# A change to a kernel

A Trainium2 kernel in raw Bass. Each change is traced through the code before it is run; then its result is given, and at the end why.

## The inputs

From the reference program:

~~~python
D_MODEL = 1024
BATCH = 1
SEQ = 256
DEPTH = 2
HEAD_DIM = 64
BRANCH_WIDTH = D_MODEL
N_BRANCH = 3
SSM_INNER = BRANCH_WIDTH
SSM_HEAD_DIM = 64
SSM_HEADS = SSM_INNER // SSM_HEAD_DIM
SSM_GROUPS = 4
SSM_HEADS_PER_GROUP = SSM_HEADS // SSM_GROUPS
SSM_STATE = 128
SSM_CONV_DIM = SSM_INNER + 2 * SSM_GROUPS * SSM_STATE
CONV_WIDTH = 4
SSD_CHUNK = 128
SWA_HEADS = BRANCH_WIDTH // HEAD_DIM
SWA_KV_HEADS = 4
SWA_GROUP = SWA_HEADS // SWA_KV_HEADS
SWA_WINDOW = 128
SWA_BLOCK = 128
FOX_HEADS = BRANCH_WIDTH // HEAD_DIM
FOX_BLOCK = 128
ROPE_THETA = 10000.0
NORM_EPS = 1e-6
IN_SIZES = (SSM_CONV_DIM, SSM_INNER, SSM_HEADS,
            SWA_HEADS * HEAD_DIM, SWA_KV_HEADS * HEAD_DIM, SWA_KV_HEADS * HEAD_DIM, BRANCH_WIDTH,
            FOX_HEADS * HEAD_DIM, FOX_HEADS * HEAD_DIM, FOX_HEADS * HEAD_DIM, FOX_HEADS, BRANCH_WIDTH,
            N_BRANCH * D_MODEL)
N_IN = sum(IN_SIZES)
DEPTH_2 = 1
MEM_LEN = 256
SSM_WIDTH = 512
SSM_GROUP = 16
SSM_STATE_2 = 64
def setup_inputs(seed=0):
    out = dict(first_inputs(seed))
    for name, value in second_inputs(seed + 1).items():
        if name != "x":
            out[name + "_2"] = value
    return out
def setup_inputs(seed=0):
    import zlib
    import numpy as np
    out = dict(_drawn_inputs(seed))
    spreads = {}
    factors = {'sinks': 3.731,
     'g_mem_2': 8.0,
     'lam_re_2': 64.0,
     'log_dt_2': 173.504,
     'c_im_2': 28.816,
     'g_q_2': 26.126,
     'g_k_2': 35.378,
     'g_qm_2': 6.594,
     'g_km_2': 7.961,
     'b_group_2': 52.976,
     'b_expert_2': 36.951,
     'lam_im_2': 8.0,
     'b_re_2': 8.0,
     'b_im_2': 8.0,
     'c_re_2': 8.0,
     'w_glu_2': 4.385,
     'g_ffn_2': 6.909}
    for name, (base, spread) in spreads.items():
        noise = np.random.default_rng([zlib.crc32(name.encode()), seed]).standard_normal(out[name].shape)
        drawn = base * np.exp(spread * noise) if base else spread * noise
        out[name] = __import__('jax').numpy.asarray(drawn.astype(out[name].dtype))
    for name, factor in factors.items():
        out[name] = (out[name] * factor).astype(out[name].dtype)
    return out
~~~

## The kernel

This version passes the check below. Parts that the changes do not touch are left out, as marked.

~~~python
from contextlib import ExitStack
from dataclasses import dataclass
import numpy as np
import concourse.bass as bass
from concourse import mybir
F32 = mybir.dt.float32
F32R = mybir.dt.float32r
BF16 = mybir.dt.bfloat16
I32 = mybir.dt.int32
ALU = mybir.AluOpType
ACT = mybir.ActivationFunctionType
AX = mybir.AxisListType.X
ADD, SUB, MUL, MAX, MIN = ALU.add, ALU.subtract, ALU.mult, ALU.max, ALU.min
# ... lines 14 to 23 left out
LAYERS = 2
AHEAD = 3
PK = 2
CH = 512
# ... lines 28 to 63 left out
    for _ in range(head):
# ... lines 65 to 71 left out
    for _ in main:
        pass
def run(steps):
    for _ in steps:
# ... lines 76 to 79 left out
        for _ in range(pieces):
            next(main)
    for _ in main:
        pass
def idle(n):
    for _ in range(n):
# ... lines 86 to 88 left out
class Awaited:
    def __init__(self):
        self.n = {}
    def __call__(self, sem, by=1):
        self.n[sem.name] = self.n.get(sem.name, 0) + by
        return self.n[sem.name]
class Own:
    def __init__(self, engine, sem):
        self.engine, self.sem, self.n = engine, sem, {}
        self.last = None
    def did(self, inst, sem=None, value=None):
        sem = self.sem if sem is None else sem
        if value is None:
            value = self.n.get(sem.name, 0) + 1
        self.n[sem.name] = value
        inst.then_inc(sem, 1)
        self.last = (sem, value)
    def prev(self):
        sem, value = self.last
        self.engine.wait_ge(sem, value)
# ... lines 109 to 128 left out
class Chunk:
# ... lines 130 to 136 left out
    scale: object = None
    bias: object = None
# ... lines 139 to 145 left out
def build(nc, d, out):
    ctx = ExitStack()
    with ctx:
# ... lines 149 to 157 left out
        in_ident, in_consts, in_cols, in_rows, in_mem, in_pos = (sem("in_" + n) for n in ("ident", "consts", "cols", "rows", "mem", "pos"))
# ... lines 159 to 161 left out
        in_bias = [sem(f"in_bias{i}") for i in range(2)]
        in_gates, gates_stored = sem("in_gate_bias"), sem("gate_bias_stored")
        in_b, in_c = ([sem(f"in_{n}{i}") for i in range(2)] for n in ("b_quarter", "c_quarter"))
        w_hi, w_lo, w_used, bias_used = sem("w_hi_made"), sem("w_lo_made"), sem("w_used"), sem("bias_used")
# ... lines 166 to 168 left out
        squares_summed, rs_guess, tanh_made, half_made, gates_hi, cum_made, exp_abs, a_made, sink_exp, ya_squared, exp_soft, trig_made, dt5_made, rad_made, gelu_tanh, glu_tanh, gate_silu, wheel_trig = (
            sem(n) for n in ("squares_summed", "rs_guess", "tanh_made", "half_made", "gates_hi_made", "cum_made", "exp_abs", "a_made", "sink_exp", "ya_squared", "exp_soft",
                             "trig_made", "dt5_made", "rad_made", "gelu_tanh", "glu_tanh", "gate_silu", "wheel_trig"))
        var_made, abs_made, max_made, sink_sum, conv_made, ya_made, soft_in, angle_made, rad_in, gelu_in, scaled_made = (
            sem(n) for n in ("var_made", "abs_made", "max_made", "sink_sum", "conv_made", "ya_made", "soft_in", "angle_made", "rad_in", "gelu_in", "scaled_made"))
# ... lines 174 to 186 left out
        consts = sb("consts", 1280)
        small_cols = sb("small_cols", d["cols"].shape[1])
# ... lines 189 to 195 left out
        bias_rows = [sb(f"bias{i}", CH) for i in range(2)]
# ... lines 197 to 207 left out
        ident, upto, ones_gt = consts[:, 0:128], consts[:, 128:256], consts[:, 256:512]
        ones, above = consts[:, 256:384], consts[:, 384:512]
        causal01 = consts[:, 128:256]
# ... lines 211 to 215 left out
        cosT, sinT = tok(consts[:, 896:960]), tok(consts[:, 960:1024])
# ... lines 217 to 223 left out
        def stat(n):
            a = small[:, at[0]:at[0] + n]
            at[0] += n
            if at[0] > 1888:
                raise ValueError("statistics area is full")
            return a
        nrm = (stat(2 * T), stat(T), stat(T), stat(T))
        row_r, row_q, row_h, row_inv = (stat(T) for _ in range(4))
        at[0] += -at[0] % 8
        inv_at = at[0]
        stat(3 * T)
        inv_halves = over_tile("inv_halves", 3 * T, "small", inv_at)[:, :]
        dt, adt, z_a, q_a, z_f, q_f = (tok(stat(32)) for _ in range(6))
        lf2 = tok(stat(T * 64))
        lf = lf2[:, :, 0:16]
        narrow = tok(stat(T * NARROW))
        dtr, fr_ = narrow[:, :, 0:16], narrow[:, :, 16:32]
        na, decs = stat(16), stat(32)
        ss8, r8, tmp8 = stat(8), stat(8), stat(8)
        att = {n: (stat(T * h), stat(T * h)) for n, h in (("b", HEADS), ("c", HEADS), ("dsa", 8), ("mem", 4))}
        es_b = stat(T * HEADS)
        ang, sn2, cs2, tmp2, n2 = (stat(64) for _ in range(5))
        sn3, cs3 = tok(sn2), tok(cs2)
        dt5, rad, th, thn, tht, c5, s5, nr, ni, fr5, fi5, den = (stat(ST) for _ in range(12))
        wc, ws = [c5] + [stat(ST) for _ in range(7)], [s5] + [stat(ST) for _ in range(7)]
        at[0] += -at[0] % 8
        inverse = over_tile("inverse", S, "small", at[0])[0:3, :]
        head_stats, mem_stats = ([stat(T * n) for _ in range(3)] for n in (9, 8))
        wi_all, top8 = stat(4 * T), stat(8 * T)
        lg, le = stat(T * NGRP), stat(T * EXP)
        red_g = stat(T)
        g_gate, g_hot, key_g = stat(T), stat(T * NGRP), stat(T)
# ... lines 256 to 262 stand in the diff
        COLS1, COLS2 = d["cols_at"][0:2], d["cols_at"][2]
        ROWS1, ROWS2 = d["rows_at"][0:2], d["rows_at"][2]
        scaled_splits = [0]
        def split(tag, src, pair, n_k, ready=None, heads=None, col0=None, whole=False):
            scaled_splits[0] += col0 is not None and not whole
            return Split(tag, src, pair, n_k, ready, heads, col0, scaled_splits[0], whole)
        def cols_of(tag, w, c0, n, dst3, dcol, kind="plain", scale=None, lhs=hT, whole=False):
            got = []
            for o in range(0, n, CH):
                m = min(CH, n - o)
                got.append(Chunk((tag, o // CH), lhs, w[:, c0 + o:c0 + o + m], KD, m, kind,
                                 dst=lambda t, o=o, m=m: dst3[:, t, dcol + o:dcol + o + m], scale=scale, whole=whole))
            return got
        def mix_of(tag, y3, n_k, wg, wp, bias, first, lhs=None, **ready):
            whole = n_k < KD
            yk = lhs if lhs is not None else (y_all[:, 0:n_k, :],) if whole else tuple(a[:, 0:n_k, :] for a in yT)
            hk = (h_all,) if whole else hT
            sp = None if y3 is None else split(tag, y3, yk, n_k, whole=whole, **ready)
            got = []
            for i, n0 in enumerate(range(0, D, CH)):
                got.append(Chunk((tag, "gate", i), hk, wg[:, n0:n0 + CH], KD, CH, "gate", bias=None if bias is None else bias[:, n0:n0 + CH],
# ... lines 284 to 287 left out
        def out_of(tag, w, ready, whole=False, scale=None):
            yk = (y_all,) if whole else yT
            sp = split(tag, m3, yk, KD, ready, whole=whole)
            sp.scale = scale
# ... lines 292 to 315 left out
        gates_raw = merged[:, 0:LAYERS * G]
        gates_half = [over_tile(f"gates_{n}", LAYERS * G, "merged", (i + 1) * P)[:, :] for i, n in enumerate(("hi", "lo"))]
        bias_halves = [over_tile(f"bias_halves{i}", CH, f"bias{i}")[0:3, :] for i in range(2)]
        L = []
        for l in range(LAYERS):
# ... lines 321 to 328 left out
            e["mamba"] = (cols_of(("xbc1", l), w, XBC + D, D, xbc[1], 0) + cols_of(("za", l), w, ZA, D, za, 0, "silu")
                          + cols_of(("qb", l), w, QB, D, qb, 0, scale=HD ** -0.5) + cols_of(("kv", l), w, KV, CH, kvb, 0)
                          + cols_of(("zb", l), w, ZB, D, zb, 0, "silu"))
            e["window"] = (cols_of(("cq", l), w, CQ, D, cq, 0, scale=HD ** -0.5)
# ... lines 333 to 336 left out
            e["forget"] = mix(0, "ya", y_a, ready=(y_a_ready, l + 1), col0=c["ssm_norm"]) + mix(1, "yb", y_b, heads=("b", l))
            e["last"] = mix(2, "yc", y_c, heads=("c", l)) + out_of(("out", l), d["w_out"][l], (merged_ready, 8 * (l + 1)))
            L.append(e)
# ... lines 340 to 358 left out
        def gate_place(tag):
            if tag == "dsa":
                return lambda n, t: scratch[2 * n + t][:, :]
            tile = R[{"mem": 7, "ssm": 5}[tag]]
            return lambda n, t: tile[:, (2 * n + t) * CH:(2 * n + t + 1) * CH]
        def mix2(i, tag, y3, wup, lhs=None, first=False, **ready):
            yk, place = (y_all[:, 0:4, :],) if lhs is None else lhs, gate_place(tag)
            sp = None if y3 is None else split((tag, 2), y3, yk, 4, whole=True, **ready)
# ... lines 367 to 374 left out
        gates_s, products_s = mix2(0, "ssm", None, "w_up_ssm", lhs=(ysT,))
# ... lines 376 to 378 left out
        e2["last"] = products_s + out_of("out2", d["w_out_2"], (merged_ready, 8 * LAYERS + 8), whole=True, scale=0.5)
# ... lines 380 to 388 left out
        for l in range(LAYERS):
            for stage in ("first", "mamba", "window", "forget", "last"):
                for c in L[l][stage]:
# ... lines 392 to 436 left out
        def halves(n):
            hi, lo = w_halves[n % 4]
            _, cols, k = pieces[n]
            return tuple(a[:, 0:k * cols].rearrange("p (k n) -> p k n", k=k) for a in (hi, lo))
        def raw_of(n):
            c = (n % 6) * PK * CH
            _, cols, k = pieces[n]
# ... lines 444 to 448 left out
        def tensor_program(e):
            nx = Awaited()
            bulk, bulk2, ssm_banks, work, mixed = Banks([0, 1, 2, 3]), Banks([0, 1]), Banks([2, 3]), Banks([4, 5, 6]), Banks([7])
            score_banks, turn_bank = Banks([4, 5]), Banks([6])
            n_piece, n_used, n_bias = [0], [0], [0]
# ... lines 454 to 503 left out
            def dense(chunks):
                for c in chunks:
# ... lines 506 to 539 left out
                    if c.bias is not None:
                        slot = n_bias[0] % 2
                        n_bias[0] += 1
                        e.wait_ge(in_bias[slot], 16 * ((n_bias[0] + 1) // 2))
                        for t, (b, bank) in enumerate(got):
                            done = e.matmul(bank[:, 0:c.n], inverse[:, t * P:(t + 1) * P], bias_halves[slot][:, 0:c.n], start=True, stop=False)
                        done.then_inc(bias_used, 1)
# ... lines 547 to 563 left out
            def attention(tag, units, heads, dv, keys_of, products, rest, v_of, p_buf, pT_buf):
                per_bank = min(CH // dv, heads)
                filled = {}
                for i in range(len(units) + 2):
                    if i < len(units):
# ... lines 569 to 571 left out
                        last = [products(h0 + j, t, got[j][1][:, 0:keys], not rest) for j in range(2)]
                        for added in rest:
                            last = [added(h0 + j, t, got[j][1][:, 0:keys]) for j in range(2)]
                        for j in range(2):
                            last[j].then_inc(full[got[j][0]], 1)
# ... lines 577 to 607 left out
            def mamba(l):
# ... lines 609 to 626 left out
                e.matmul(bank[:, 16:32], upto, adt[:, 1, :], start=True, stop=True).then_inc(full[b], 1)
# ... lines 628 to 643 left out
                for n in range(len(todo) + 1):
                    if n < len(todo):
                        e.wait_ge(lhs_ready, nx(lhs_ready))
# ... lines 647 to 651 left out
                    if n >= 1:
                        t, g = todo[n - 1]
                        e.wait_ge(m_ready, nx(m_ready))
# ... lines 655 to 684 left out
            def forget(l):
# ... lines 686 to 710 left out
            def prepare():
# ... lines 712 to 714 left out
                e.wait_ge(normed_made, nx(normed_made, T))
# ... lines 716 to 737 left out
            def norm_split(s):
                e.wait_ge(normed_made, nx(normed_made, T))
# ... lines 740 to 774 left out
            def ssm():
                await_drained((("u2", 0), 1))
                transposes(("uT",), blocks_of(u3, 4))
                await_drained(("uT", 1))
                def inputs(u):
                    k, j2 = divmod(u, 2)
                    e.wait_ge(in_b[k % 2], 32 * (k // 2 + 1))
                    for w in range(2):
                        b, bank = take(ssm_banks, ("bu", k, j2, w))
                        for j in range(2):
                            done = e.matmul(bank[:, j * S:(j + 1) * S], quarter_mats(k)[w][:, 2 * j2 + j, :], uT[:, k, :], start=True, stop=True)
                        done.then_inc(full[b], 1)
                def outputs(k):
                    e.wait_ge(states_ready, k + 1)
                    e.wait_ge(quarter_scaled, k + 1)
                    b, bank = take(work, ("ys", k))
                    for j in range(4):
                        for w in range(2):
                            done = e.matmul(bank[:, 0:S], quarter_mats(k)[2 + w][:, j, :], by_k(v_at[k % 2][w], 4)[:, j, :],
                                            start=(j == 0 and w == 0), stop=(j == 3 and w == 1))
                    done.then_inc(full[b], 1)
                inputs(0)
                yield
                for u in range(8):
                    if u >= 2 and u % 2 == 0:
                        outputs(u // 2 - 1)
                    if u < 7:
                        inputs(u + 1)
                    yield
                outputs(3)
                yield
                e.wait_ge(gelu_ready, 1)
                e.wait_ge(in_glu, 16)
                w = R[0][:, :].rearrange("p (k n) -> p k n", k=4)
                for k in range(0, 4, 2):
                    b, bank = take(work, ("glu", k))
                    for j in range(2):
                        for kk in range(4):
                            done = e.matmul(bank[:, j * S:(j + 1) * S], w[:, kk, (k + j) * P:(k + j + 1) * P], ysT[:, kk, :], start=(kk == 0), stop=(kk == 3))
                    done.then_inc(full[b], 1)
                yield
# ... lines 816 to 840 left out
            def moe():
# ... lines 842 to 848 left out
                e.matmul(bank[:, 0:EXP], upto, m0, start=True, stop=True)
                e.matmul(bank[:, EXP:2 * EXP], ones, m0, start=True, stop=False)
                e.matmul(bank[:, EXP:2 * EXP], upto, m1, start=False, stop=True)
# ... lines 852 to 921 left out
            for l in range(LAYERS):
                weave(dense(L[l]["first"]), first(l), n_pieces(L[l]["first"]), FIRST, 0)
                e.wait_ge(in_consts, 16)
                e.wait_ge(masks_made, 1)
                weave(dense(L[l]["mamba"]), mamba(l), n_pieces(L[l]["mamba"]), MAMBA)
                weave(dense(L[l]["window"]), window(l), n_pieces(L[l]["window"]), WINDOW)
                weave(dense(L[l]["forget"]), forget(l), n_pieces(L[l]["forget"]), FORGET)
                if l < LAYERS - 1:
                    weave(dense(L[l]["last"]), next_norm(l + 1), n_pieces(L[l]["last"]), NEXT)
                else:
                    weave(dense(L[l]["last"]), prepare(), n_pieces(L[l]["last"]), PREPARE)
# ... lines 933 to 936 left out
            braid(dense(e2["side"]), S=ssm(), C=sparse(), M=memory())
            run(dense(e2["memory"]))
            e.wait_ge(y_ssm_done, 1)
            weave(dense(e2["last"]), bridge(), n_pieces(e2["last"]), BRIDGE)
# ... lines 941 to 949 left out
        def vector_program(v):
            nx = Awaited()
# ... lines 952 to 960 left out
            def tt(out_, a, b, op, sem=None, value=None):
                o.did(v.tensor_tensor(out_, a, b, op), sem, value)
            def ts(out_, a, s1, s2, op0, op1=None, sem=None, value=None):
                o.did(v.tensor_scalar(out_, a, s1, s2, op0) if op1 is None else v.tensor_scalar(out_, a, s1, s2, op0, op1), sem, value)
            def stt(out_, a, s1, b, op0, op1, sem=None, value=None):
                o.did(v.scalar_tensor_tensor(out_, a, s1, b, op0, op1), sem, value)
# ... lines 967 to 981 stand in the diff
                o.did(v.tensor_reduce(ss, parts.rearrange("p (t h) -> p t h", h=2), AX, ADD))
                o.prev()
                rsqrt(r, ss, 1.0 / D, tmp)
                return r
            def normalize(src3, dst3):
                r = rms_factor()
                for t in range(T):
                    ts(dst3[:, t, :], src3[:, t, :], r[:, t:t + 1], None, MUL, sem=normed_made)
            def split_half(s, half):
# ... lines 991 to 996 left out
                for j in range(T):
                    hi, lo = (a[:, 4 * half:4 * half + 4, j * P:(j + 1) * P] for a in s.pair)
                    v.wait_ge(half_made, nx(half_made))
                    tt(lo, by_k(scratch[2 + j][:, :], 4), hi.bitcast(F32), SUB, split_made)
            def row_factor():
                r = rms_factor()
                ts(row_r, r, 1.0, None, MUL)
                ts(row_q, r, HD ** -0.5, None, MUL)
                ts(row_h, r, 0.5, None, MUL, sem=factor_made)
                tt(row_inv, r, nrm[1], MUL)
# ... lines 1007 to 1012 left out
            def do_split(s):
                groups = list(groups_of(s))
                w = width_of(s)
                if s.whole:
                    for g, (dst,), k in groups if s.col0 is not None else ():
# ... lines 1018 to 1020 left out
                if s.col0 is None:
                    for g, (hi, lo), k in groups:
                        b, n, bank = await_full(("split", s.tag, g))
                        v.wait_ge(half_made, nx(half_made))
                        tt(lo, by_k(bank[:, 0:w * P], w), hi.bitcast(F32), SUB, drained[b], n)
                    return
                for g in range(len(groups) + 1):
# ... lines 1028 to 1033 left out
                    if g:
                        hi, lo = groups[g - 1][1]
                        v.wait_ge(half_made, nx(half_made))
                        tt(lo, by_k(scratch[2 + (g - 1) % 2][:, 0:w * P], w), hi.bitcast(F32), SUB, split_made)
            def evict(c, tiles):
                for t in tiles if c.out != "turned" else ():
                    if c.out == "silu":
                        e_t = scratch[n_silu[0] % 2]
                        n_silu[0] += 1
                        v.wait_ge(tanh_made, nx(tanh_made))
                        ts(e_t[:, 0:c.n], e_t[:, 0:c.n], 0.5, 0.5, MUL, ADD)
# ... lines 1045 to 1060 left out
                    elif c.out == "gate":
                        await_drained((c.name, t))
                        ts(scratch[2 + t][:, :], scratch[2 + t][:, :], 0.5, 0.5, MUL, ADD)
# ... lines 1064 to 1076 left out
            def feed(upto):
                while n_fed[0] <= min(upto, n_halved - 1):
# ... lines 1079 to 1082 left out
            def dense(chunks):
                for c in chunks:
                    if c.split is not None:
# ... lines 1086 to 1094 left out
            def log1p_exp_neg_abs(r, x, z, q):
                stt(r, x, -1.0, x, MUL, MAX, abs_made)
                v.wait_ge(exp_abs, nx(exp_abs))
                ts(z, r, 2.0, None, ADD)
# ... lines 1099 to 1105 left out
                ts(q, z, 1.0 / 17, None, MUL)
# ... lines 1107 to 1114 left out
            def mamba(l):
                col = COLS1[l]
                for half in range(2):
# ... lines 1118 to 1133 left out
                    v.wait_ge(tanh_made, nx(tanh_made))
# ... lines 1135 to 1214 left out
            def attention(tag, units, heads, dv, keys_of, y3, stats_of, sink=None, gated=False):
# ... lines 1216 to 1218 left out
                for i in range(len(units) + 2):
                    if i < len(units):
# ... lines 1221 to 1231 left out
                        ts(mx, mx, -1.0, None, MUL, sem=max_made)
# ... lines 1233 to 1241 left out
            def finish(tag, g, t, h0, unit, heads, dv, nh, y3, mx_all, sum_all, sink, gated):
                c = t * heads + h0
                sm, mx = sum_all[:, c:c + nh], mx_all[:, c:c + nh]
                if sink is not None:
# ... lines 1246 to 1248 left out
                    v.wait_ge(sink_exp, nx(sink_exp))
# ... lines 1250 to 1287 left out
            def forget(l):
# ... lines 1289 to 1382 left out
            def sparse():
# ... lines 1384 to 1389 left out
                ss, r, tmp = head_stats
# ... lines 1391 to 1420 left out
                for t in range(T):
# ... lines 1422 to 1426 left out
                    for par in range(2):
                        b, n, bank = await_full(("isc", t, par))
                        for j in range(2):
                            h = 2 * j + par
                            ts(isc if first else tmp_i, bank[:, j * S:(j + 1) * S], 0.0, wi[:, h:h + 1], MAX, MUL, *((drained[b], n) if j else ()))
# ... lines 1432 to 1455 left out
            def memory():
# ... lines 1457 to 1460 left out
                ss, r, tmp = mem_stats
# ... lines 1462 to 1481 left out
            def ssm():
                gre, gim = grown
                tmp = by_k(side_tmp, 4)
# ... lines 1485 to 1668 left out
            def rows_to_store(q):
                b, n, bank = await_full(("rows", q))
                ts(row_f, bank[:, 0:4:2], 0.0, SKIP, ALU.is_equal, MUL)
# ... lines 1672 to 1679 left out
            def moe():
# ... lines 1681 to 1696 left out
                for x in range(BLOCKS + 1):
                    for i in range(units_in(x)):
# ... lines 1699 to 1702 left out
                        if y is not None and y < BLOCKS:
# ... lines 1704 to 1737 left out
            def first(l):
                if l == 0:
                    v.wait_ge(in_cols, 16)
                    split_half(L[l]["h"], 0)
                yield
                split_half(L[l]["h"], 1)
                row_factor()
                yield
                if l == 0:
                    v.wait_ge(in_ident, 16)
                    v.wait_ge(in_consts, 16)
                    o.did(v.tensor_copy(maskbf[:, 0:3 * P], consts[:, 512:896]))
                    o.did(v.tensor_copy(picks[:, :], consts[:, 1250:1267]))
# ... lines 1751 to 1755 left out
            def next_norm(l):
                yield
                split_half(L[l]["h"], 0)
                yield
            for l in range(LAYERS):
                weave(dense(L[l]["first"]), first(l), n_pieces(L[l]["first"]), FIRST, 0)
                weave(dense(L[l]["mamba"]), mamba(l), n_pieces(L[l]["mamba"]), MAMBA)
                weave(dense(L[l]["window"]), window(l), n_pieces(L[l]["window"]), WINDOW)
                weave(dense(L[l]["forget"]), forget(l), n_pieces(L[l]["forget"]), FORGET)
                if l < LAYERS - 1:
                    weave(dense(L[l]["last"]), next_norm(l + 1), n_pieces(L[l]["last"]), NEXT)
                else:
                    weave(dense(L[l]["last"]), prepare(), n_pieces(L[l]["last"]), PREPARE)
# ... lines 1769 to 1777 left out
            braid(dense(e2["side"]), S=ssm(), C=sparse(), M=memory())
            run(dense(e2["memory"]))
            weave(dense(e2["last"]), bridge(), n_pieces(e2["last"]), BRIDGE)
            moe()
        @block.scalar
        def scalar_program(a):
            nx = Awaited()
# ... lines 1785 to 1794 left out
            def feed(upto):
                while n_fed[0] <= min(upto, n_halved - 1):
                    n = n_fed[0]
                    n_fed[0] += 1
                    a.wait_ge(in_raw[n % 6], 16 * (n // 6 + 1))
# ... lines 1800 to 1810 stand in the diff
            def squares(src3, junk3, h):
# ... lines 1812 to 1824 stand in the diff
                    a.copy(s.pair[0][:, 4 * half:4 * half + 4, j * P:(j + 1) * P], by_k(scratch[2 + j][:, :], 4)).then_inc(half_made, 1)
            def do_split(s):
                w = width_of(s)
                if s.whole:
                    for g, (dst,), k in groups_of(s) if s.col0 is None else ():
                        b, bank = await_full(("split", s.tag, g))
                        if s.scale is None:
                            a.copy(dst, by_k(bank[:, 0:w * P], w)).then_inc(drained[b], 1)
                        else:
                            a.mul(dst, by_k(bank[:, 0:w * P], w), s.scale).then_inc(drained[b], 1)
                    return
                for g, (hi, lo), k in groups_of(s):
                    if s.col0 is None:
# ... lines 1838 to 1842 left out
            def evict(c, tiles):
# ... lines 1844 to 1849 left out
                for t in tiles:
                    if c.out == "plain":
# ... lines 1852 to 1854 left out
                        else:
                            by = row_r if c.scale is None else row_q
                            a.mul(c.dst(t), bank[:, 0:c.n], by[:, t:t + 1]).then_inc(drained[b], 1)
                    elif c.out == "silu":
# ... lines 1859 to 1861 left out
                        a.activation(scratch[len(silus) % 2][:, 0:c.n], bank[:, 0:c.n], ACT.Tanh, scale=row_h[:, t:t + 1]).then_inc(tanh_made, 1)
                        silus.append((c.name, t))
                    elif c.out == "gate" and c.whole:
                        b, bank = await_full((c.name, t))
                        a.activation(c.dst(t), bank[:, :], ACT.Tanh, scale=0.5).then_inc(drained[b], 1)
                    elif c.out == "gate":
                        if gate_free[t] is not None:
                            a.wait_ge(*gate_free[t])
                        if t == 0 and c.split is not None and c.split.col0 is not None and not c.split.whole:
                            a.wait_ge(split_made, 4 * c.split.order)
                        b, bank = await_full((c.name, t))
                        a.activation(scratch[2 + t][:, :], bank[:, :], ACT.Tanh, scale=row_h[:, t:t + 1]).then_inc(drained[b], 1)
# ... lines 1874 to 1884 left out
            def dense(chunks):
                for c in chunks:
                    if c.split is not None:
# ... lines 1888 to 1905 left out
            def exp_of_abs(r):
                a.wait_ge(abs_made, nx(abs_made))
                a.activation(r, r, ACT.Exp, scale=-1.0).then_inc(exp_abs, 1)
            def mamba(l):
                for half in range(2):
# ... lines 1911 to 1917 left out
                    a.wait_ge(conv_made, nx(conv_made))
                    a.activation(R[3 + half][:, :], R[half][:, :], ACT.Tanh, scale=0.5).then_inc(tanh_made, 1)
# ... lines 1920 to 1929 left out
                a.activation(na, a_log, ACT.Exp).then_inc(a_made, 1)
                yield
                b, bank = await_full(("decs", l))
                a.activation(decs, bank[:, 0:32], ACT.Exp).then_inc(drained[b], 1)
# ... lines 1934 to 1939 left out
                for n in range(9):
                    if n < 8:
                        if n >= 2:
                            await_full(("yd", l, n - 2))
                        b, bank = await_full(("seg", l, n))
                        a.activation(dec[n % 2], bank[:, :], ACT.Exp).then_inc(drained[b], 1)
# ... lines 1946 to 1952 stand in the diff
                per_bank = min(CH // dv, heads)
                filled = {}
                for i in range(len(units) + 2):
                    if i < len(units):
                        t, h0 = units[i]
                        keys, c = keys_of(t), t * heads + h0
                        a.wait_ge(max_made, nx(max_made))
                        for j in range(2):
                            b, bank = await_full(("sc", tag, i, j))
                            a.activation(p_buf[i % 2][:, j * keys:(j + 1) * keys], bank[:, 0:keys], ACT.Exp,
                                         bias=mx_all[:, c + j:c + j + 1], accum_out=sum_all[:, c + j:c + j + 1]).then_inc(drained[b], 1)
# ... lines 1964 to 1967 left out
                    if i >= 2 and sink:
                        t, h0 = units[i - 2]
                        for j in range(2):
                            g = (t, (h0 + j) // per_bank)
                            filled[g] = filled.get(g, 0) + 1
                            if filled[g] == per_bank:
                                c = t * heads + g[1] * per_bank
                                a.wait_ge(sink_sum, nx(sink_sum))
                                a.activation(es_b[:, c:c + per_bank], es_b[:, c:c + per_bank], ACT.Exp).then_inc(sink_exp, 1)
# ... lines 1977 to 1990 left out
            def forget(l):
# ... lines 1992 to 1999 left out
            def sin_cos(sn, cs, x, tmp, made):
                a.wait_ge(angle_made, nx(angle_made))
                a.activation(sn, x, ACT.Sin)
                a.wait_ge(angle_made, nx(angle_made))
                a.activation(cs, tmp, ACT.Sin).then_inc(made, 1)
            def prepare():
                ldt = small_cols[:, COLS2["log_dt"]:COLS2["log_dt"] + ST]
                a.activation(dt5, ldt, ACT.Exp).then_inc(dt5_made, 1)
                a.wait_ge(rad_in, 1)
                a.activation(rad, rad, ACT.Exp).then_inc(rad_made, 1)
# ... lines 2010 to 2012 left out
                yield
                a.wait_ge(in_mem, 32)
                rms_factor(mem3, normed)
# ... lines 2016 to 2022 stand in the diff
                yield
# ... lines 2024 to 2030 stand in the diff
                yield
                yield from attention("mem", UNITS_MEM, 4, 128, lambda t: S, p_9, pT_9, att["mem"])
            def ssm():
                copy_blocks(("uT",), uT, 4)
                yield
                yield from idle(8)
                g1 = gelu_tmp
                a.wait_ge(gelu_in, 1)
                a.activation(g1, g1, ACT.Tanh, scale=0.5 * 2.0 * (2.0 / np.pi) ** 0.5).then_inc(gelu_tanh, 1)
                yield
                for k in (0, 2):
                    b, bank = await_full(("glu", k))
                    a.activation(g1[:, k * S:(k + 2) * S], bank[:, :], ACT.Tanh, scale=0.5).then_inc(drained[b], 1)
                yield
            def softmax(x):
                a.wait_ge(soft_in, nx(soft_in))
                a.activation(x, x, ACT.Exp).then_inc(exp_soft, 1)
# ... lines 2048 to 2050 left out
            def high_half(u):
# ... lines 2052 to 2054 left out
                elif u < 4:
                    await_full(((("ssm", 2), "branch", 1), 1))
# ... lines 2057 to 2073 left out
            def bridge():
# ... lines 2075 to 2078 left out
                for step in (copy_quarter, square_quarter, high_quarter):
                    for q in range(2):
                        step(q)
                yield
# ... lines 2083 to 2093 stand in the diff
                for f in range(0, 8, 2):
                    fill(0, f)
                late = []
                for x in range(BLOCKS + 1):
                    for i in range(units_in(x)):
                        u = first_unit(x) + i
                        if i == 0 and x >= 2:
# ... lines 2101 to 2103 left out
                            for n in range(2):
                                b, _ = acc[("down", x - 2, n)]
# ... lines 2106 to 2118 left out
                        if x < BLOCKS and i == 5:
# ... lines 2120 to 2122 left out
                            a.activation(by_k(hid[x % 2], 4), apart(banks[b][:, :], 4), ACT.Silu, scale=row_factors[:, x:x + 1]).then_inc(drained[b], 1)
# ... lines 2124 to 2130 left out
            def first(l):
                if l == 0:
                    split_half(L[l]["h"], 0)
                    a.wait_ge(in_x[0], 16 * T)
                yield
                split_half(L[l]["h"], 1)
                if l == 0:
                    squares(x3, normed, 0)
                    a.wait_ge(in_x[1], 16 * T)
                else:
# ... lines 2141 to 2147 stand in the diff
                    a.wait_ge(in_gates, 16 * LAYERS)
                    a.copy(gates_half[0], gates_raw).then_inc(gates_hi, 1)
                yield
            def next_norm(l):
                yield
                split_half(L[l]["h"], 0)
# ... lines 2154 to 2157 left out
            for l in range(LAYERS):
                weave(dense(L[l]["first"]), first(l), n_pieces(L[l]["first"]), FIRST, 0)
                weave(dense(L[l]["mamba"]), mamba(l), n_pieces(L[l]["mamba"]), MAMBA)
                weave(dense(L[l]["window"]), window(l), n_pieces(L[l]["window"]), WINDOW)
                weave(dense(L[l]["forget"]), forget(l), n_pieces(L[l]["forget"]), FORGET)
                if l < LAYERS - 1:
                    weave(dense(L[l]["last"]), next_norm(l + 1), n_pieces(L[l]["last"]), NEXT)
                else:
                    weave(dense(L[l]["last"]), prepare(), n_pieces(L[l]["last"]), PREPARE)
            await_drained(((("out", LAYERS - 1), 1), 1))
# ... lines 2168 to 2173 left out
            braid(dense(e2["side"]), S=ssm(), C=sparse(), M=memory())
            run(dense(e2["memory"]))
            weave(dense(e2["last"]), bridge(), n_pieces(e2["last"]), BRIDGE)
            moe()
# ... lines 2178 to 2197 stand in the diff
                f_r, f_i = (bc(x[:, 4 * k:4 * k + 4], P) for x in (fr5, fi5))
                g.wait_ge(in_c[k % 2], 32 * (k // 2 + 1))
                g.tensor_tensor(tmc[0], c0, f_i, MUL)
                o.did(g.tensor_tensor(tmc[1], c1, f_i, MUL))
                o.prev()
                g.tensor_tensor(c0, c0, f_r, MUL)
                o.did(g.tensor_tensor(c1, c1, f_r, MUL))
                o.prev()
                g.tensor_tensor(c0, c0, tmc[1], SUB)
                o.did(g.tensor_tensor(c1, c1, tmc[0], ADD))
                o.prev()
                o.did(g.tensor_scalar(c1, c1, -1.0, None, MUL), quarter_scaled)
                o.prev()
            def table():
# ... lines 2212 to 2216 left out
                for j in range(8):
# ... lines 2218 to 2220 left out
                    for y, x1, x2, op in ((o_c, c_, s_, SUB), (o_s, s_, c_, ADD)):
                        o.did(g.tensor_tensor(y, a_c, x1, MUL))
                        o.did(g.tensor_tensor(t_, a_s, x2, MUL))
                        o.prev()
                        if (j, op) == (7, ADD):
                            g.tensor_tensor(y, y, t_, op).then_inc(table_made, 1)
# ... lines 2227 to 2239 stand in the diff
                    g.wait_ge(drained[b], n)
                g.indirect_dma_start(d["y_rows"][:, :], bass.IndirectOffsetOnAxis(ap=row_i[:, x:x + 1], axis=0), y_out[x % 2][:, :], None,
                                     bounds_check=2 * S - 1, oob_is_err=False).then_inc(scattered[x % 2], 16)
            def moe():
                for q in range(4):
                    dst, src = quarter_of(q)
                    g.wait_ge(ht_hi_made, q + 1)
                    g.tensor_tensor(dst[1], src, dst[0].bitcast(F32), SUB).then_inc(ht_lo_made, 1)
# ... lines 2248 to 2255 stand in the diff
            n_piece, n_fed = [0], [0]
            def feed(upto):
                while n_fed[0] <= min(upto, len(pieces) - 1):
# ... lines 2259 to 2277 left out
            def prepare():
                b, n = acc[("pv", ("c", LAYERS - 1), 1, 1)]
# ... lines 2280 to 2294 left out
            def ssm():
                yield
                for u in range(8):
                    if u in (1, 3):
                        for w in range(2):
                            b, n = acc[("bu", u // 2, 1, w)]
                            s.wait_ge(full[b], n)
                        load_b(u // 2 + 2)
                    if u in (3, 5):
                        b, n = acc[("ys", (u - 3) // 2)]
                        s.wait_ge(full[b], n)
                        load_c((u - 3) // 2 + 2)
                    if u == 6:
                        s.wait_ge(states_ready, 2)
                        s.dma_start(R[0][:, :].rearrange("p (k n) -> p k n", k=4), d["w_glu"].rearrange("(k p) n -> p k n", p=P)).then_inc(in_glu, 16)
                    yield
                yield
                yield
# ... lines 2313 to 2316 left out
            s.dma_start(ident, d["consts"][:, 0:P]).then_inc(in_ident, 16)
# ... lines 2318 to 2321 left out
            s.dma_start(consts[:, P:1280], d["consts"][:, P:1280]).then_inc(in_consts, 16)
            for l in range(LAYERS):
                load_rows(l)
                if l == 0:
                    for m in range(LAYERS):
                        s.dma_start(gates_raw[:, m * G:(m + 1) * G], d["rows"][:, ROWS1[m] + 80:ROWS1[m] + 80 + 3 * D].rearrange("a (p g) -> p (a g)", p=P)).then_inc(in_gates, 16)
                run(dense(L[l]["first"] + L[l]["mamba"] + L[l]["window"] + L[l]["forget"]))
                if l < LAYERS - 1:
                    run(dense(L[l]["last"]))
                else:
                    weave(dense(L[l]["last"]), prepare(), n_pieces(L[l]["last"]), PREPARE)
# ... lines 2333 to 2343 left out
            braid(dense(e2["side"]), S=ssm(), C=idle(14), M=idle(8))
# ... lines 2345 to 2372 left out
            weave(dense(e2["last"]), bridge(), n_pieces(e2["last"]), BRIDGE)
# ... lines 2374 to 2478 left out
~~~

## The check

Each version is built for the chip and then run in the instruction-level simulator with its race detector on. The run must end, and the outputs must be finite and agree with the reference within bounds. A version can fail by a data race, a semaphore race, a deadlock, NaN or inf, wrong values, a read of memory that it has not written, or a refusal by the build. The simulator fills memory that was never written with NaN and refuses most reads of bytes that still belong to an earlier tile.

## Change 1, to the kernel above

~~~diff
--- before.py
+++ after.py
@@ -256,7 +256,6 @@
         ep = stat(T * EPG)
         by_group = stat(T * EXP)
         top1, top2, hot1, hot2, tot, key_1, key_2 = stat(T), stat(T), stat(T * EPG), stat(T * EPG), stat(T), stat(T), stat(T)
-        table_junk = stat(1)
         dt_bias, a_log, d_skip, sinks, f_bias = (rows[:, 16 * i:16 * i + 16] for i in range(5))
         g_q, g_k, g_qm, g_km = rows2[:, 0:64], rows2[:, 64:128], rows2[:, 128:256], rows2[:, 256:384]
         b_grp, b_exp = rows2[:, 384:388], rows2[:, 388:420]
@@ -967,15 +966,14 @@
             def rsqrt(r, x, scale, tmp):
                 ts(x, x, scale, EPS, MUL, ADD, var_made)
                 v.wait_ge(rs_guess, nx(rs_guess))
-                for _ in range(2):
-                    tt(tmp, r, r, MUL)
-                    o.prev()
-                    tt(tmp, tmp, x, MUL)
-                    o.prev()
-                    ts(tmp, tmp, -0.5, 1.5, MUL, ADD)
-                    o.prev()
-                    tt(r, r, tmp, MUL)
-                    o.prev()
+                tt(tmp, r, r, MUL)
+                o.prev()
+                tt(tmp, tmp, x, MUL)
+                o.prev()
+                ts(tmp, tmp, -0.5, 1.5, MUL, ADD)
+                o.prev()
+                tt(r, r, tmp, MUL)
+                o.prev()
             def rms_factor():
                 parts, ss, r, tmp = nrm
                 v.wait_ge(squares_summed, nx(squares_summed))
@@ -1800,11 +1798,6 @@
                     if n >= 4:
                         a.wait_ge(*used_at[n - 4])
                     a.copy(halves(n)[0], raw_of(n)).then_inc(w_hi, 1)
-            def rsqrt(r, x):
-                a.wait_ge(var_made, nx(var_made))
-                o.did(a.activation(r, x, ACT.Ln))
-                o.prev()
-                a.activation(r, r, ACT.Exp, scale=-0.5).then_inc(rs_guess, 1)
             def square(src3, junk3, t, h):
                 return a.activation(junk3[:, t, h * CH:(h + 1) * CH], src3[:, t, h * CH:(h + 1) * CH], ACT.Square,
                                     accum_out=nrm[0][:, 2 * t + h:2 * t + h + 1])
@@ -1812,13 +1805,9 @@
                 for t in range(T):
                     done = square(src3, junk3, t, h)
                 return done
-            def root():
-                parts, ss, r, tmp = nrm
-                rsqrt(r, ss)
             def rms_factor(src3, junk3):
                 squares(src3, junk3, 0)
                 squares(src3, junk3, 1).then_inc(squares_summed, 1)
-                root()
             def split_half(s, half):
                 for j in range(T):
                     await_drained(("split", s.tag, 2 * half + j))
@@ -1946,7 +1935,6 @@
                     yield
                 a.wait_ge(ya_made, l + 1)
                 a.activation(R[3][:, :], R[5][:, :], ACT.Square).then_inc(ya_squared, 1)
-                rsqrt(r8, ss8)
                 yield
             def attention(tag, units, heads, dv, keys_of, p_buf, pT_buf, stats_of, sink=False):
                 mx_all, sum_all = stats_of
@@ -2016,7 +2004,6 @@
                 yield
                 yield
             def sparse():
-                rsqrt(*head_stats[1::-1])
                 yield
                 copy_blocks(("aT",), aT, KD)
                 yield
@@ -2024,7 +2011,6 @@
                 yield
                 yield from attention("dsa", UNITS_DSA, 8, HD, lambda t: S, p_9, pT_9, att["dsa"])
             def memory():
-                rsqrt(*mem_stats[1::-1])
                 yield
                 copy_blocks(("qTm",), qT_m, 4)
                 copy_blocks(("kTm",), kT_m, 4)
@@ -2083,11 +2069,9 @@
                 copy_quarter(2)
                 square_quarter(2)
                 high_quarter(2)
-                a.activation(table_junk, consts[:, 1266:1267], ACT.Ln)
                 yield
             def moe():
                 square_quarter(3).then_inc(squares_summed, 1)
-                root()
                 high_quarter(3)
                 for u in range(EARLY, LOOK):
                     high_half(u)
@@ -2141,7 +2125,6 @@
                     for t in range(T):
                         await_drained(((("out", l - 1), 1), t))
                 squares(x3, normed, 1).then_inc(squares_summed, 1)
-                root()
                 a.wait_ge(factor_made, l + 1)
                 yield
                 if l == 0:
@@ -2178,20 +2161,27 @@
         @block.gpsimd
         def pool_program(g):
             o = Own(g, own_pool)
-            def gate_biases():
+            nx = Awaited()
+            def root(r, x):
+                g.wait_ge(var_made, nx(var_made))
+                g.tensor_scalar(r, x, -0.5, None, ALU.pow).then_inc(rs_guess, 1)
+            def norm_root():
+                root(nrm[2], nrm[1])
+            def store_gates():
                 g.wait_ge(gates_lo, 1)
                 for i, half in enumerate((0, 0, 1)):
                     for m in range(LAYERS):
                         g.dma_start(d["gate_rows"][i:i + 1, m * 3 * D:(m + 1) * 3 * D].rearrange("a (p g) -> p (a g)", p=P), gates_half[half][:, m * G:(m + 1) * G]).then_inc(gates_stored, 16)
                 g.wait_ge(gates_stored, 48 * LAYERS)
-                n = 0
-                for l in range(LAYERS):
-                    for c in L[l]["forget"] + L[l]["last"]:
-                        if c.bias is not None:
-                            if n >= 2:
-                                g.wait_ge(bias_used, n - 1)
-                            g.dma_start(bias_halves[n % 2][:, 0:c.n], c.bias).then_inc(in_bias[n % 2], 16)
-                            n += 1
+            n_bias = [0]
+            def gate_biases(upto):
+                every = [c for l in range(LAYERS) for c in L[l]["forget"] + L[l]["last"] if c.bias is not None]
+                for c in every[n_bias[0]:upto]:
+                    n = n_bias[0]
+                    n_bias[0] += 1
+                    if n >= 2:
+                        g.wait_ge(bias_used, n - 1)
+                    g.dma_start(bias_halves[n % 2][:, 0:c.n], c.bias).then_inc(in_bias[n % 2], 16)
             def scale_quarter(k):
                 c0, c1 = quarter_mats(k)[2:4]
                 tmc = [r[:, :].rearrange("p (i c) -> p i c", i=4) for r in bias_rows]
@@ -2227,13 +2217,15 @@
                         else:
                             o.did(g.tensor_tensor(y, y, t_, op))
                             o.prev()
-            def ssm():
+            def braided():
                 g.wait_ge(bias_used, sum(c.bias is not None for e in L for c in e["forget"] + e["last"]))
                 for k in range(2):
                     scale_quarter(k)
                 table()
-                for k in range(2, 4):
-                    scale_quarter(k)
+                root(*head_stats[1::-1])
+                scale_quarter(2)
+                root(*mem_stats[1::-1])
+                scale_quarter(3)
             def store_rows(x):
                 for key in (("rows", x // 2), ("down", x, 0), ("down", x, 1)):
                     b, n = acc[key]
@@ -2248,8 +2240,19 @@
                 for x in range(BLOCKS - 1):
                     store_rows(x)
                 store_rows(BLOCKS - 1)
-            gate_biases()
-            ssm()
+            norm_root()
+            store_gates()
+            for l in range(LAYERS):
+                per = len([c for c in L[l]["forget"] + L[l]["last"] if c.bias is not None])
+                gate_biases(per * l + 2)
+                if l:
+                    norm_root()
+                root(r8, ss8)
+                gate_biases(per * (l + 1))
+            for _ in range(3):
+                norm_root()
+            braided()
+            norm_root()
             moe()
         @block.sync
         def sync_program(s):
~~~

### Trace

1. Hunks in order.
- `table_junk = stat(1)` goes; later `small` offsets do not grow.
- Vector `rsqrt`: two Newton passes become one on `r, x, tmp`.
- Scalar `rsqrt` and `root` go, with all their `var_made` waits and `rs_guess` increments: in `rms_factor`, `mamba` (`r8, ss8`), `sparse`, `memory`, `moe` and `first`. The Ln table preload goes too.
- Pool gains `nx`, `root` (pow -0.5, then `rs_guess`) and `norm_root`. `gate_biases` becomes incremental, `ssm` becomes `braided` with two roots in it, and the top-level order is new.

2. Operands. `root(r, x)` is `g.tensor_scalar(r, x, -0.5, None, ALU.pow)`. Both operands are `stat` slices of `small` in SBUF, so the Trainium skill's rule that GpSimd cannot touch PSUM is kept. The instruction form matches `g.tensor_scalar(c1, c1, -1.0, None, MUL)`. The Trainium skill does not say whether pow is available there, and no printed line refuses it.
`nrm = (parts, ss, r, tmp)`, so `nrm[2], nrm[1]` is (r, ss). `head_stats` unpacks as `ss, r, tmp`, and `[1::-1]` gives (r, ss). `mem_stats` is the same. No pair is swapped.

3. Values. x is var + EPS after `ts(x, x, scale, EPS, MUL, ADD, var_made)`, hence positive. pow(x, -0.5) is the target itself, and the remaining step r*(1.5 - 0.5*x*r²) leaves it fixed. The second step served the coarse Ln/Exp guess. Is one step enough? Any ordinary pow error is squared by it. `tt(row_inv, r, nrm[1], MUL)` still finds var in `nrm[1]`, because Pool does not write x.

4. Handshake. Vector increments `var_made` at the write of x, Pool waits for it, writes r and increments `rs_guess`, and Vector waits for that before reading r. Does Vector's next write of x or tmp meet Pool's read? Vector only proceeds after `rs_guess`, which fires on completion. Each semaphore has one incrementing engine, and one request is open at a time because Vector blocks inside `rsqrt`. No count can be met by a foreign increment.
Pool's write of a reused r follows Vector's earlier reads through `var_made`, which comes later on Vector's strict FIFO queue. Printed Scalar evictions use `row_r`, `row_q` and `row_h`, not r.

5. Order for layer 0. Vector: `row_factor` in `first(0)` gives request 1, and `mamba(0)` gives request 2 for `r8`. Pool: `norm_root()` serves request 1, then `store_gates` waits for `gates_lo`. Scalar's `gates_hi` copy comes after `factor_made`, hence after root 1, so Pool having served it first is the needed order.
Chunks with bias: mix 0, 1 and 2 with two halves each, so per = 6. `gate_biases(2)` loads n = 0 and 1 with no wait. `root(r8, ss8)` takes request 2. `gate_biases(6)` loads n = 2..5, waiting `bias_used` >= 1..4. The biases are used in forget and last, after mamba, so root r8 is not behind them.

6. Layer 1. `gate_biases(8)`: n = 6 waits for 5 and n = 7 waits for 6. All six layer-0 uses happen in forget(0) and last(0), before `first(1)`. `norm_root()` then serves `first(1)`, and `root(r8, ss8)` serves `mamba(1)`. `gate_biases(12)`: n = 8..11 waits for 7..10. Does n = 7 need anything after `first(1)`? No: use 6 belongs to `last(0)`, which asks for no new root (Vector's `next_norm` only splits). No cycle.
Slots: n%2 has its own semaphore, and Tensor waits `16 * ((n_bias[0] + 1) // 2)`: 16, 16, 32, 32. These match the loads.

7. Three more `norm_root()` calls precede `braided`. One is visible, `rms_factor(mem3, normed)` in `prepare`. The others lie in left-out lines; the count cannot be checked there.

8. Waits removed from Scalar: did they protect anything? In `first`, Scalar still has `a.wait_ge(factor_made, l + 1)`, made from r, so it lies after Vector's read of `parts`. For the later norms the next `squares` rewrites `nrm[0]`. Tensor waits `normed_made`; the code that orders Scalar's next `squares` is partly left out.
In `moe`, `high_quarter(3)` does not touch r or ss in the printed lines.

9. Removed wait in `mamba`: Scalar writes `R[3]` by Square, and Vector then reduces it to `ss8` before `var_made`. Scalar may now go on to window evictions before that reduction. Does some `c.dst(t)` of the window chunks lie in `R[3]`? The tile map and the wait lines 1852-1854 are left out. The next printed write, `R[3 + half]` in `mamba(1)`, waits `conv_made`, which closes it for the next layer only. This stays a possible race, unproved.

10. `sparse` and `memory`: Scalar's removed rsqrt was followed by `copy_blocks(("aT",)...)` and by `qTm`. Those await PSUM banks filled from data normalized after the root, so Scalar is ordered by them.

11. `braided` on Pool: wait for all `bias_used` (12), then `scale_quarter(0)`, `scale_quarter(1)`, `table()`, head root, `scale_quarter(2)`, mem root, `scale_quarter(3)`. Quarters 0 and 1 need `in_c` 32 on slots 0 and 1. Quarter 2 needs `in_c[0]` >= 64, from `load_c(2)`, issued by Sync at u = 3 after bank ("ys", 0) is full. Tensor fills it in `outputs(0)` at u = 2, the fourth section of its `ssm`.

12. Can the head root starve? `outputs(0)` needs `quarter_scaled` >= 1 and `states_ready` >= 1. The table and the first two quarters precede the head root and need nothing printed from `sparse`. The head root precedes quarter 2, so it does not wait for `load_c(2)`.

13. Can the mem root starve? Pool holds it until `load_c(2)` lands, hence until Tensor's `outputs(0)`. If Tensor's `memory()` reached the `qTm` transposes before u = 2 of `ssm`, or Vector's mem rsqrt stood before its states for k = 0, the cycle would close. The interleaving is made by `braid`, whose body and order are left out. The reverse hazard is `outputs(3)` needing quarter 3, which stands behind the mem root. The printed lines neither form the cycle nor exclude it.

14. Final root: Vector's `moe` rms follows all braid work, and `norm_root()` follows quarter 3 and precedes Pool's `moe()`, whose `ht_hi_made` waits come from Scalar code that no longer waits for the root. No cycle.

15. Weighing. The root handshake, operand order, bias counts and numerics hold. The riskiest new access is Pool's write of r, closed by `g.wait_ge(var_made, nx(var_made))` and Vector's `rs_guess` wait. The main remaining risk is a hang at the mem root behind quarter 2, then a race on `R[3]`. Neither follows from printed lines, so a pass is forecast with moderate confidence.

Verdict before the run: it passes the check (chance of passing: 62 in 100).

### Result

The version was refused by the build.

~~~text
AssertionError: tensor_scalar on nc.gpsimd: op0=pow and op1=bypass must each be one of bypass, add, subtract, mult, max, min, is_equal, is_gt, is_ge, is_le, is_lt, the Pool engine's TENSOR_SCALAR op set (neuron-cc: NCC_IXCG966 "Instruction engine check failed (Pool)"; a bit-vector op pair is a Vector-engine-only form there, NCC_IBIR766). not_equal and the bit-vector ops run on nc.vector.tensor_scalar; divide, pow, mod and abs_max on neither engine's tensor_scalar
  line 2161, in build: @block.gpsimd
  line 2243, in pool_program: norm_root()
  line 2169, in norm_root: root(nrm[2], nrm[1])
  line 2167, in root: g.tensor_scalar(r, x, -0.5, None, ALU.pow).then_inc(rs_guess, 1)
~~~

## Trying a fix

The message refuses the first call of `norm_root()`: `op0=pow` is outside the Pool engine's TENSOR_SCALAR op set, and pow is on neither engine's `tensor_scalar`. The change set this off by writing `g.tensor_scalar(r, x, -0.5, None, ALU.pow)` in Pool's `root`. Five requests before `braided`, its two roots and the final one all reach that line, so mending `root` mends all. This repair supplies a good guess from listed ops alone. Reading x's bits as an integer, scaling by -0.5 and adding 1597463007 gives an inverse-root guess within about 4 percent. Two Newton passes on Pool bring it near 5e-6, and Vector's single pass does the rest. They need scratch, and the `tmp` of each tuple is idle until `rs_guess`, so no statistics space is added.

~~~diff
--- before.py
+++ after.py
@@ -2163,9 +2163,23 @@
             o = Own(g, own_pool)
             nx = Awaited()
-            def root(r, x):
+            def root(x, r, tmp):
                 g.wait_ge(var_made, nx(var_made))
-                g.tensor_scalar(r, x, -0.5, None, ALU.pow).then_inc(rs_guess, 1)
+                o.did(g.tensor_scalar(r.bitcast(I32), x.bitcast(I32), -0.5, 1597463007.0, MUL, ADD))
+                o.prev()
+                for i in range(2):
+                    o.did(g.tensor_tensor(tmp, r, r, MUL))
+                    o.prev()
+                    o.did(g.tensor_tensor(tmp, tmp, x, MUL))
+                    o.prev()
+                    o.did(g.tensor_scalar(tmp, tmp, -0.5, 1.5, MUL, ADD))
+                    o.prev()
+                    done = g.tensor_tensor(r, r, tmp, MUL)
+                    if i == 0:
+                        o.did(done)
+                        o.prev()
+                    else:
+                        done.then_inc(rs_guess, 1)
             def norm_root():
-                root(nrm[2], nrm[1])
+                root(*nrm[1:4])
             def store_gates():
                 g.wait_ge(gates_lo, 1)
@@ -2223,7 +2237,7 @@
                     scale_quarter(k)
                 table()
-                root(*head_stats[1::-1])
+                root(*head_stats)
                 scale_quarter(2)
-                root(*mem_stats[1::-1])
+                root(*mem_stats)
                 scale_quarter(3)
             def store_rows(x):
@@ -2248,5 +2262,5 @@
                 if l:
                     norm_root()
-                root(r8, ss8)
+                root(ss8, r8, tmp8)
                 gate_biases(per * (l + 1))
             for _ in range(3):
~~~

Every op left in `root` is mult or add, both in the listed set. Each Pool step waits for the previous one, and `var_made` and `rs_guess` fence `tmp` as they fence r. Three Newton passes in all reach float32 rounding. The new risk is the integer view: it must be converted by value on read and write. Behind the build error may still lie a hang at the mem root behind quarter 2, or the possible race on `R[3]`. A pass is somewhat more likely than not. Chance of passing: 66 in 100.

The patched version passed the check.

The run confirms that the integer view converts by value and that the three Newton passes meet the bounds; the patched version was not run on a chip. The cause's "Five requests before `braided`" is false: Pool serves seven there, ten in all. The patch cures the fault for the check. That `tmp8` and the `tmp` of `head_stats` and `mem_stats` are idle while Pool uses them rests partly on left-out lines, where Vector makes those requests. The patch gives up the single-instruction root, now nine per request. Restoring Vector's second pass could replace one Pool pass, undoing that line.

## Why change 1 failed

The deciding rule comes from the message: an operation must belong to the set that the engine has for that instruction form. The omitted second operation counts as bypass and is allowed, so the first alone is at fault. No semaphore value, schedule or data enters into it. Before the change Scalar made the guess with `ACT.Ln` and `ACT.Exp` activations, so Pool's set was never asked for a power.

On a chip. The build refuses this version, so no program exists and nothing reaches a chip.

The trace in hindsight. Step 2 went wrong. It compared the refused instruction with `g.tensor_scalar(c1, c1, -1.0, None, MUL)`, but that line shows only that the form with MUL builds. The operation had changed to `ALU.pow`, and the step closed with "no printed line refuses it", treating silence as permission. The diff itself flagged the doubt: this is the first printed `ALU.pow`, on an engine whose printed arithmetic elsewhere is MUL, SUB and ADD. Step 15 then left the operation out of its risks.

Step 10 states that the awaited banks hold data normalized after the root, without a printed line that shows it for `aT` or `qTm`.

The suspicions of steps 9 and 13, a race on `R[3]` and a hang at the second root in `braided`, concern an order of waits that the patched version keeps, and it passed in the simulator. The three `norm_root()` calls of step 7 stand there too.

To carry over. When a computation moves to another engine, check the ALU operation against that engine's allowed set for that exact instruction form; a neighbouring line of the same form with a different operation proves nothing about it. Here `pow` was refused in `tensor_scalar` on Pool, while a guess from the integer view and Newton passes, made of mult and add alone, was built and passed.
